# A change to a kernel

A Trainium2 kernel in Tile for eight cores. Each change is traced through the code before it is run; then its result is given, and at the end why.

## The inputs

From the reference program:

~~~python
D_MODEL = 1024
BATCH = 1
SEQ = 1024
DEPTH = 1
D_MIX = D_MODEL
D_POOL = D_MIX // 2
D_CONV = D_MIX - D_POOL
POOL_WINDOWS = (2, 4, 8, 16)
N_POOL_GROUPS = len(POOL_WINDOWS)
POOL_GROUP = D_POOL // N_POOL_GROUPS
CONV_WIDTH = 31
N_CONV_HEADS = 4
CONV_HEAD = D_CONV // N_CONV_HEADS
D_IN = D_POOL + 2 * D_CONV
N_GROUPS = 4
EXPERTS_PER_GROUP = 8
N_EXPERTS = N_GROUPS * EXPERTS_PER_GROUP
TOP_K_FINE = 2
D_EXPERT = D_MODEL // 2
MOE_BLOCK = 128
D_PLE = 256
LN_EPS = 1e-5
DN_ALPHA = (2 * DEPTH) ** 0.25
DN_BETA = (8 * DEPTH) ** -0.25
kernel_name = "hybrid_pool_conv_hmoe_deepnorm"
_drawn_inputs = setup_float32
def setup_float32(seed: int = 0) -> dict:
    key = jax.random.key(0)
    k = jax.random.split(key, 26)
    f32 = jnp.float32
    nrm = lambda kk, shape, s: jax.random.normal(kk, shape, f32) * s
    L = DEPTH
    return {
        "x": nrm(k[0], (BATCH, SEQ, D_MODEL), 1.0),
        "p": nrm(k[1], (DEPTH, BATCH, SEQ, D_PLE), 1.0),
        "w_in": nrm(k[2], (L, D_MODEL, D_IN), D_MODEL ** -0.5),
        "w_pool_mix": nrm(k[3], (L, N_POOL_GROUPS, POOL_GROUP, POOL_GROUP), POOL_GROUP ** -0.5),
        "pool_scale": 1.0 + nrm(k[4], (L, D_POOL), 0.1),
        "w_dw": nrm(k[5], (L, CONV_WIDTH, D_CONV), CONV_WIDTH ** -0.5),
        "b_dw": nrm(k[6], (L, D_CONV), 0.01),
        "conv_ln_g": 1.0 + nrm(k[7], (L, D_CONV), 0.05),
        "conv_ln_b": nrm(k[8], (L, D_CONV), 0.01),
        "w_out": nrm(k[9], (L, D_MIX, D_MODEL), D_MIX ** -0.5 * DN_BETA),
        "ln1_g": 1.0 + nrm(k[10], (L, D_MODEL), 0.05),
        "ln1_b": nrm(k[11], (L, D_MODEL), 0.01),
        "w_coarse": nrm(k[12], (L, D_MODEL, N_GROUPS), D_MODEL ** -0.5),
        "b_coarse": nrm(k[13], (L, N_GROUPS), 0.01),
        "w_fine": nrm(k[14], (L, D_MODEL, N_EXPERTS), D_MODEL ** -0.5),
        "b_fine": nrm(k[15], (L, N_EXPERTS), 0.01),
        "w_gate": nrm(k[16], (L, N_EXPERTS, D_MODEL, D_EXPERT), D_MODEL ** -0.5),
        "w_up": nrm(k[17], (L, N_EXPERTS, D_MODEL, D_EXPERT), D_MODEL ** -0.5),
        "w_down": nrm(k[18], (L, N_EXPERTS, D_EXPERT, D_MODEL), D_EXPERT ** -0.5 * DN_BETA),
        "ln2_g": 1.0 + nrm(k[19], (L, D_MODEL), 0.05),
        "ln2_b": nrm(k[20], (L, D_MODEL), 0.01),
        "w_ple_proj": nrm(k[21], (L, D_PLE, D_MODEL), D_PLE ** -0.5 * DN_BETA),
        "w_ple_gate": nrm(k[22], (L, D_MODEL, D_MODEL), D_MODEL ** -0.5),
        "ln3_g": 1.0 + nrm(k[23], (L, D_MODEL), 0.05),
        "ln3_b": nrm(k[24], (L, D_MODEL), 0.01),
    }
def setup_float32(seed=0):
    import zlib
    import numpy as np
    out = dict(_drawn_inputs(seed))
    spreads = {}
    factors = {'b_dw': 8.0,
     'conv_ln_g': 3.51,
     'conv_ln_b': 23.682,
     'ln1_b': 4.179,
     'b_coarse': 25.034,
     'b_fine': 25.139,
     'ln2_b': 6.087,
     'ln3_b': 5.698}
    for name, (base, spread) in spreads.items():
        noise = np.random.default_rng([zlib.crc32(name.encode()), seed]).standard_normal(out[name].shape)
        drawn = base * np.exp(spread * noise) if base else spread * noise
        out[name] = __import__('jax').numpy.asarray(drawn.astype(out[name].dtype))
    for name, factor in factors.items():
        out[name] = (out[name] * factor).astype(out[name].dtype)
    return out
def setup_inputs():
    return {k: jnp.asarray(v).astype(jnp.bfloat16) for k, v in setup_float32(0).items()}
~~~

## The kernel

This version passes the check below. Lines that stand in the diff are not repeated here, as marked.

~~~python
import concourse.bass as bass
import concourse.tile as tile
from concourse import mybir
BF = mybir.dt.bfloat16
F32 = mybir.dt.float32
I32 = mybir.dt.int32
U32 = mybir.dt.uint32
ACT = mybir.ActivationFunctionType
ALU = mybir.AluOpType
AX = mybir.AxisListType
ALPHA = 2.0 ** 0.25
EPS = 1e-5
NC = 8
T = 128
HALO = 30
XW = T + HALO
BLK = 16
GROUPS = [list(range(8))]
def input_shard_spec():
    return {"p": (None, None, ("core_a", "core_b", "hbm"), None)}
def kernel(tc, ins, outs):
    nc = tc.nc
    v, s, g, t = nc.vector, nc.scalar, nc.gpsimd, nc.tensor
    out = outs[0]
    sb_cm = tc.sbuf_pool(name="sb", bufs=1)
    ps_cm = tc.psum_pool(name="ps", bufs=1)
    dr_cm = None
    with sb_cm as sb, ps_cm as ps:
        def T_(shape, dt, name, tag=None, bufs=1):
            return sb.tile(shape, dt, name=name, tag=tag or name, bufs=bufs)
        def PA(shape, dt, name):
            return ps.tile(shape, dt, name=name, tag="A", bufs=4)
        def PC(name):
            return ps.tile([128, 512], F32, name=name, tag="C", bufs=4)
        sync_dep = mybir.DependencyInfo(mybir.DependencyClass.Sync, mybir.DependencyReason.DATA)
        chain = []
        def bulk(out, in_, depth=2, after=None):
            i = nc.sync.dma_start(out=out, in_=in_)
            if len(chain) >= depth:
                tc.add_manual_dep(i.ins, chain[-depth].ins.name, sync_dep, reason="bulk load depth")
            if after is not None:
                tc.add_manual_dep(i.ins, after.ins.name, sync_dep, reason="bulk load gate")
            chain.append(i)
            return i
        E = mybir.EngineType
        FIXED = {E.PE, E.DVE, E.Activation, E.Pool, E.SP}
        ms = tc.manual_schedule(engines=FIXED)
        ms.__enter__()
        w_in = ins["w_in"][0]
        win = [T_([128, 8, 512], BF, f"win{j}", tag=f"w3{j}") for j in range(3)]
        def load_win(j, h, eng=None):
            src = w_in[h * 512:(h + 1) * 512, j * 512:(j + 1) * 512].rearrange("(k p) c -> p k c", p=128)
            dst = win[j][:, 4 * h:4 * h + 4]
            if eng is not None:
                eng.dma_start(out=dst, in_=src)
            else:
                nc.sync.dma_start(out=dst, in_=src)
        wdw = T_([31, 512], BF, "wdw", tag="dw")
        nc.scalar.dma_start(out=wdw[:], in_=ins["w_dw"][0])
# ... lines 60 to 67 stand in the diff
        x2 = ins["x"][0]
        nc.sync.dma_start(out=x_sb[:], in_=x2[bass.ds(pid * T, T), :])
        hoff = (pid + 7) % 8
        nc.sync.dma_start(out=xh_sb[:], in_=x2[bass.ds(hoff * T + (T - HALO), HALO), :])
        load_win(2, 1)
        load_win(1, 0)
        load_win(1, 1)
        vec = T_([12, 128], BF, "vec")
        r = 0
        for nm in ("conv_ln_g", "conv_ln_b", "pool_scale"):
            nc.sync.dma_start(out=vec[r:r + 4, :], in_=ins[nm][0].rearrange("(r c) -> r c", c=128))
            r += 4
        load_win(0, 0)
        load_win(0, 1)
        wpm = T_([128, 4, 128], BF, "wpm")
        nc.sync.dma_start(out=wpm[:], in_=ins["w_pool_mix"][0].rearrange("g c d -> c g d"))
        wout = T_([128, 8, 1024], BF, "wout", tag="RC")
# ... lines 85 to 91 stand in the diff
                if j not in part:
                    continue
                dst = T_([128, k, 4096 // k], BF, f"e{le}{j}", tag=f"w{le}{j}")
                lst.append(dst)
                sv = ins[nm][0][bass.ds(pid + 8 * le, 1)].rearrange("o (k p) c -> p (o k) c", p=128)
# ... lines 97 to 118 stand in the diff
        ones = T_([1, 128], BF, "ones")
        v.memset(ones[:], 1.0)
        allones = T_([128, 128], BF, "allones")
        v.memset(allones[:], 1.0)
        aI = T_([128, 2, 128], BF, "aI")
        v.tensor_scalar(aI[:, 0], ident[:], ALPHA, None, ALU.mult)
        v.scalar_tensor_tensor(out=aI[:, 1], in0=ident[:], scalar=ALPHA, in1=aI[:, 0], op0=ALU.mult, op1=ALU.subtract)
        mhalf = T_([128, 1], F32, "mhalf")
        v.memset(mhalf[:], -0.5)
        dum = T_([128, 1], F32, "dum")
        s.activation(dum[:], mhalf[:], ACT.Silu)
        def warm(n):
            wz = PA([128, 4, 128], F32, "wz")
            for _ in range(n):
                t.matmul(wz[:], lhsT=ident[:], rhs=ident[:].unsqueeze(1).to_broadcast([128, 4, 128]), start=True, stop=True)
        cum = T_([128, 128], BF, "cum")
        g.memset(cum[:], 1.0)
        g.affine_select(out=cum[:], in_=cum[:], pattern=[[1, 128]], compare_op=ALU.is_gt, fill=0.0, base=0, channel_multiplier=-1)
        iot_i = T_([128, 32], I32, "iot_i")
        g.iota(iot_i[:], pattern=[[1, 32]], base=-256, channel_multiplier=0)
        tg_i = T_([128, 16], I32, "tg_i")
        g.iota(tg_i[:], pattern=[[1, 16]], base=1, channel_multiplier=0)
        invc = T_([128, 4, 128], F32, "invc", tag="sg", bufs=2)
        def rsqrt(dst, var):
            v.tensor_scalar(dst, var, EPS, None, ALU.add)
            g.tensor_tensor(dst, dst, mhalf[:], ALU.pow)
        warm(4)
        wdwT = T_([128, 4, 31], BF, "wdwT")
        pw = PA([128, 4, 32], BF, "pw")
        for m in range(4):
            t.transpose(pw[:, m, 0:31], wdw[:, m * 128:(m + 1) * 128], ident[0:31, 0:31])
        v.tensor_scalar(wdwT[:], pw[:, :, 0:31], 0.5, None, ALU.mult)
        warm(5)
        diag = [T_([128, 31, 128], BF, f"diag{m}", tag=f"RB{m}") for m in range(4)]
        def diag_pool(m, k0, k1):
            g.affine_select(out=diag[m][:, k0:k1], in_=wdwT[:, m, k0:k1].unsqueeze(2).to_broadcast([128, k1 - k0, 128]),
                            pattern=[[0, k1 - k0], [-1, 128]], compare_op=ALU.is_equal, fill=0.0, base=0, channel_multiplier=1)
        def diag_dve(m, k0, k1):
            v.tensor_tensor(diag[m][:, k0:k1], ident[:].unsqueeze(1).to_broadcast([128, k1 - k0, 128]),
# ... lines 158 to 165 stand in the diff
        v.tensor_scalar(pidf[:, 1:2], pidf[:, 0:1], 0.0, None, ALU.is_gt)
        xT = T_([128, 8, XW], BF, "xT", tag="c2")
        px = [PA([128, 4, 128], BF, "px") for _ in range(2)]
        for k in range(8):
            t.transpose(px[k // 4][:, k % 4], x_sb[:, k * 128:(k + 1) * 128], ident[:])
        v.tensor_copy(xT[:, 0:4, HALO:], px[0][:])
        s.copy(xT[:, 4:8, HALO:], px[1][:])
        pxh = PA([128, 8, 32], BF, "pxh")
        for k in range(8):
            t.transpose(pxh[:, k, 0:HALO], xh_sb[:, k * 128:(k + 1) * 128], ident[0:HALO, 0:HALO])
        v.tensor_scalar(xT[:, :, 0:HALO], pxh[:, :, 0:HALO], pidf[:, 1:2], None, ALU.mult)
        v.scalar_tensor_tensor(out=cum[:], in0=ident[:], scalar=-256.0, in1=cum[:], op0=ALU.mult, op1=ALU.add)
        iot = T_([128, 32], F32, "iot")
        v.tensor_copy(iot[:], iot_i[:])
        tg = T_([128, 16], F32, "tg")
        v.tensor_copy(tg[:], tg_i[:])
        v.tensor_scalar(pidf[:, 0:1], pidf[:, 0:1], 128.0, None, ALU.mult)
        for i, w in enumerate((2, 4, 8, 16)):
            v.tensor_scalar(invc[:, i, 0:16], tg[:], pidf[:, 0:1], float(w), ALU.add, ALU.min)
        v.reciprocal(invc[:, :, 0:16], invc[:, :, 0:16])
        diag_dve(3, 8, 16)
        tb = T_([128, 4, XW], F32, "tb", tag="d2")
        uT = T_([128, 4, XW], BF, "uT", tag="ut")
        up = T_([128, 4, XW], F32, "up", tag="e2")
        def zmm(j):
            pz = [PA([128, XW], F32, f"pz{m}") for m in range(4)]
            for h in range(2):
                for m in range(4):
                    for k in range(4 * h, 4 * h + 4):
                        t.matmul(pz[m][:], lhsT=win[j][:, k, m * 128:(m + 1) * 128], rhs=xT[:, k, :], start=(k == 0), stop=(k == 7))
            return pz
        pm = [PC("pm0"), PC("pm1")]
        for k in range(8):
            for q in range(2):
                t.matmul(pm[k // 4][:, (k % 4) * 128:(k % 4 + 1) * 128], lhsT=xT[:, k, HALO:], rhs=aI[:, q], start=(q == 0 and k % 4 == 0), stop=False)
        pz = zmm(2)
        for m in range(4):
            s.activation(tb[:, m], pz[m][:], ACT.Tanh, scale=0.5)
        pz = zmm(1)
        for m in range(4):
            v.scalar_tensor_tensor(out=uT[:, m], in0=tb[:, m], scalar=1.0, in1=pz[m][:], op0=ALU.add, op1=ALU.mult)
        diag_pool(2, 0, 31)
        diag_dve(3, 16, 31)
        pcs = {}
        st6 = T_([128, 4, 6], F32, "st6")
        mv = T_([128, 4, 2], F32, "mv")
        rs = T_([128, 4], F32, "rs")
# ... lines 213 to 219 stand in the diff
        pl = T_([128, 4, 128], F32, "pl", tag="sg", bufs=2)
        plb = T_([128, 4, 128], BF, "plb", tag="aT", bufs=2)
        def conv(m):
# ... lines 223 to 229 stand in the diff
            rsqrt(rs[:, m:m + 1], mv[:, m, 1:2])
        def head_apply(m):
            v.tensor_scalar(xh[:, m], pcs[m][:, 0:128], mv[:, m, 0:1], rs[:, m:m + 1], ALU.subtract, ALU.mult)
        def head_out(m):
            pt = PA([128, 128], BF, "pt")
            t.transpose(pt[:], xh[:, m], ident[:])
            s.activation(catT[:, 4 + m], pt[:], ACT.Silu, scale=vcol[:, m:m + 1], bias=vcol[:, 4 + m:5 + m])
        def mixmm(k, ns=(0, 1)):
            for n in ns:
                t.matmul(pm[n][:], lhsT=catT[:, k, :], rhs=wout[:, k, n * 512:(n + 1) * 512], start=False, stop=(k == 7))
        conv(0)
        pv = PA([128, 12], BF, "pv")
        t.transpose(pv[:], vec[:], ident[0:12, 0:12])
        v.tensor_copy(vcol[:], pv[:])
        pz = zmm(0)
        for m in range(4):
            s.copy(up[:, m], pz[m][:])
        head_stats(0)
        head_apply(0)
        conv(1)
        v.tensor_add(sa[:, :, 1:], up[:, :, 1:], up[:, :, :XW - 1])
        head_out(0)
        head_stats(1)
        v.tensor_add(s4[:, :, 3:], sa[:, 1:4, 3:], sa[:, 1:4, 1:XW - 2])
        head_apply(1)
        v.tensor_add(s8[:, :, 7:], s4[:, 1:3, 7:], s4[:, 1:3, 3:XW - 4])
        v.tensor_add(s16[:, :, 15:], s8[:, 1:2, 15:], s8[:, 1:2, 7:XW - 8])
        for i, src in enumerate((sa[:, 0], s4[:, 0], s8[:, 0], s16[:, 0])):
            v.tensor_mul(pl[:, i], src[:, HALO:], invc[:, i])
        v.tensor_sub(plb[:], pl[:], up[:, :, HALO:])
        conv(2)
        head_out(1)
        head_stats(2)
        head_apply(2)
        conv(3)
        pp = PA([128, 4, 128], F32, "pp")
        for i in range(4):
            t.matmul(pp[:, i], lhsT=wpm[:, i], rhs=plb[:, i], start=True, stop=True)
        head_out(2)
        v.tensor_tensor(catT[:, 0:4], pp[:], vcol[:, 8:12].unsqueeze(2).to_broadcast([128, 4, 128]), ALU.mult)
        gpk = T_([128, 8], F32, "gpk")
        g.tensor_copy(gpk[:], gbpk[:, 0])
        wrg = T_([128, 8, 36], F32, "wrg", tag="f2")
        g.tensor_tensor(wrg[:], wr[:], gpk[:].unsqueeze(2).to_broadcast([128, 8, 36]), ALU.mult)
        bbc = T_([128, 8, 128], BF, "bbc", tag="d2")
        g.tensor_copy(bbc[:], gbpk[:, 1].unsqueeze(2).to_broadcast([128, 8, 128]))
        wrh = T_([128, 2, 8, 36], BF, "wrh", tag="dw")
        mixmm(4)
        mixmm(5)
        head_stats(3)
        head_apply(3)
        for k in range(4):
            mixmm(k, (0,))
        mixmm(6, (0,))
        mixmm(0, (1,))
        head_out(3)
        v.tensor_copy(wrh[:, 0], wrg[:])
        v.tensor_tensor(wrh[:, 1], wrg[:], wrh[:, 0], ALU.subtract)
        mixmm(1, (1,))
        mixmm(2, (1,))
        mixmm(7, (0,))
# ... lines 291 to 303 stand in the diff
            for n in range(2):
                v.bn_stats(st[:, n], src[n][:])
            return finish_stats(st, mv1, tagp)
        def finish_stats(st, mv1, tagp):
            v.bn_aggr(mv1[:], st[:])
            r1 = T_([128, 2], F32, tagp + "rs")
            rsqrt(r1[:, 0:1], mv1[:, 1:2])
            v.tensor_scalar(r1[:, 1:2], mv1[:, 0:1], r1[:, 0:1], -1.0, ALU.mult, ALU.mult)
            return mv1, r1
        def ln_apply(dst, src, mv1, r1):
            v.tensor_scalar(dst[:, 0:512], src[0][:], mv1[:, 0:1], r1[:, 0:1], ALU.subtract, ALU.mult)
            s.activation(dst[:, 512:1024], src[1][:], ACT.Identity, scale=r1[:, 0:1], bias=r1[:, 1:2])
        mv1, r1 = ln_stats(pm, "l1")
        xb = T_([128, 1024], BF, "xb", tag="i2")
        ln_apply(xb, pm, mv1, r1)
        hb = []
        for n in range(2):
            sl = slice(n * 512, (n + 1) * 512)
            ht = T_([128, 512], F32, "ht", tag="sg", bufs=2)
            hb.append(T_([128, 512], BF, "hb", tag="aT", bufs=2))
            g.tensor_mul(ht[:], xb[:, sl], gb01[:, 0, sl])
            g.tensor_add(hb[n][:], ht[:], gb01[:, 1, sl])
        rbias = T_([128, 36], F32, "rbias")
        v.tensor_copy(rbias[:], pbr[:])
# ... lines 328 to 341 stand in the diff
        v.tensor_reduce(cm[:, 0:1], L[:, 0:4], AX.X, ALU.max)
        ng = T_([128, 4], F32, "ng")
        v.tensor_scalar(ng[:], L[:, 0:4], cm[:, 0:1], -1e30, ALU.is_lt, ALU.mult)
        fm = T_([128, 4, 8], F32, "fm")
        v.tensor_tensor(fm[:], L[:, 4:36].rearrange("p (g j) -> p g j", g=4), ng[:].unsqueeze(2).to_broadcast([128, 4, 8]), ALU.add)
        fmf = fm[:].rearrange("p g j -> p (g j)")
        m8 = T_([128, 8], F32, "m8")
        v.max(m8[:], fmf)
        mask = T_([128, 32], BF, "mask")
        v.tensor_scalar(mask[:], fmf, m8[:, 1:2], None, ALU.is_ge)
        pp_ = PA([128, 32], F32, "ppos")
# ... lines 353 to 369 stand in the diff
        onehot(v, posv, 0, 1)
        s.copy(xs0[:, 0, :, 256:260], pcnt[:].rearrange("p (l S) -> p S l", S=8))
# ... lines 372 to 382 stand in the diff
                for j in range(2):
# ... lines 384 to 428 stand in the diff
            for dst, w in ((pg, wg[le]), (pu, wu[le])):
                for m in range(4):
                    for k in range(8):
                        if b == 0:
                            c = k * 32 + (le % 2) * BLK
                            rhs = xr0[:, le // 2, :, c:c + BLK]
                        else:
                            c = k * 64 + le * BLK
                            rhs = xr1[:, :, c:c + BLK]
                        t.matmul(dst[:, m], lhsT=w[:, k, m * 128:(m + 1) * 128], rhs=rhs, start=(k == 0), stop=(k == 7))
            sg = sb.tile([128, 512], F32, name="sg", tag="sg", bufs=2)
            s.activation(sg[:], pg[:].rearrange("p m c -> p (m c)"), ACT.Silu)
            aT = sb.tile([128, 4, 128], BF, name="aT", tag="aT", bufs=2)
            v.tensor_mul(aT[:].rearrange("p m c -> p (m c)"), sg[:], pu[:].rearrange("p m c -> p (m c)"))
            return aT
        def down(b, le, aT):
            u = b * 4 + le
            for n in range(2):
                py = PC("py")
                for k in range(4):
                    t.matmul(py[:], lhsT=aT[:, k], rhs=wd[le][:, k, n * 512:(n + 1) * 512], start=(k == 0), stop=(k == 3))
                if n == 0:
# ... lines 451 to 503 stand in the diff
            t.transpose(ppt[:, k], pt_sb[:, k * 128:(k + 1) * 128], ident[:])
        v.tensor_scalar(pT[:], ppt[:], 0.5, None, ALU.mult)
        ppj = [PC("ppj0"), PC("ppj1")]
# ... lines 507 to 516 stand in the diff
        warm(9)
        mv2, r2 = ln_stats(pco, "l2")
        xb2 = T_([128, 1024], BF, "xb2", tag="w02")
        ln_apply(xb2, pco, mv2, r2)
        py2 = [PA([128, 4, 128], BF, "py2") for _ in range(2)]
        for k in range(8):
            t.transpose(py2[k // 4][:, k % 4], xb2[:, k * 128:(k + 1) * 128], ident[:])
# ... lines 524 to 530 stand in the diff
                s.activation(yT[:, k], py2[1][:, k - 4], ACT.Identity, scale=sc_, bias=bi_)
        y2 = T_([128, 1024], F32, "y2", tag="w01")
        v.scalar_tensor_tensor(out=y2[:, 0:512], in0=pco[0][:], scalar=mv2[:, 0:1], in1=gb[2][:, 0:512], op0=ALU.subtract, op1=ALU.mult)
        v.scalar_tensor_tensor(out=y2[:, 0:512], in0=y2[:, 0:512], scalar=r2[:, 0:1], in1=gb[3][:, 0:512], op0=ALU.mult, op1=ALU.add)
        s.activation(y2[:, 512:], pco[1][:], ACT.Identity, scale=r2[:, 0:1], bias=r2[:, 1:2])
        g.tensor_mul(y2[:, 512:], y2[:, 512:], gb[2][:, 512:])
        g.tensor_add(y2[:, 512:], y2[:, 512:], gb[3][:, 512:])
        tg2 = T_([128, 1024], F32, "tg2", tag="w11")
        v3 = T_([128, 1024], F32, "v3", tag="w12")
        st3 = T_([128, 4, 6], F32, "st3")
        for q in range(4):
            sl = slice(q * 256, (q + 1) * 256)
            pgt = PA([128, 256], F32, "pgt")
            for k in range(8):
                t.matmul(pgt[:], lhsT=yT[:, k], rhs=wpg[k // 4][:, k % 4, sl], start=(k == 0), stop=(k == 7))
            s.activation(tg2[:, sl], pgt[:], ACT.Tanh, scale=0.5)
            v.scalar_tensor_tensor(out=tg2[:, sl], in0=tg2[:, sl], scalar=1.0, in1=ppj[q // 2][:, (q % 2) * 256:(q % 2 + 1) * 256], op0=ALU.add, op1=ALU.mult)
            v.scalar_tensor_tensor(out=v3[:, sl], in0=y2[:, sl], scalar=ALPHA, in1=tg2[:, sl], op0=ALU.mult, op1=ALU.add)
            v.bn_stats(st3[:, q], v3[:, sl])
        mv3 = T_([128, 2], F32, "mv3")
# ... lines 551 to 565 stand in the diff
~~~

## The check

Each version is built for the chip and then run in the instruction-level simulator with its race detector on. The run must end, and the outputs must be finite and agree with the reference within bounds. A version can fail by a data race, a semaphore race, a deadlock, NaN or inf, wrong values, a read of memory that it has not written, or a refusal by the build. The simulator fills memory that was never written with NaN and refuses most reads of bytes that still belong to an earlier tile. Tile gives a tile its slot at its first write; tiles of one tag take their slots in the order in which the code first writes them, while other ready work may be reordered; a deadlock over slots is found when the kernel is built.

## Change 1, to the kernel above

~~~diff
--- before.py
+++ after.py
@@ -60,8 +60,9 @@
         load_win(2, 0, nc.scalar)
         pidu = T_([128, 1], U32, "pidu")
         nc.scalar.dma_start(out=pidu[:], in_=nc.partition_id_tensor[0:1, 0:1].partition_broadcast(128))
-        rows = T_([1, 512 + 36], BF, "rows", tag="YR")
-        nc.scalar.dma_start(out=rows[:, 0:512], in_=ins["b_dw"][:, :])
+        RW = 2 * 1024
+        rows = T_([1, RW + 512 + 36], BF, "rows", tag="YR")
+        nc.scalar.dma_start(out=rows[:, RW:RW + 512], in_=ins["b_dw"][:, :])
         pid = nc.sync.partition_id()
         x_sb = T_([T, 1024], BF, "x_sb", tag="a2")
         xh_sb = T_([HALO, 1024], BF, "xh_sb", tag="b2")
@@ -85,7 +86,6 @@
         w_out = ins["w_out"][0].rearrange("(k p) c -> p k c", p=128)
         bulk(wout[:, 0:4], w_out[:, 0:4])
         bulk(wout[:, 4:8], w_out[:, 4:8])
-        gb01 = T_([128, 2, 1024], BF, "gb01", tag="V")
         wg, wu, wd = [], [], []
         def load_expert(le, after=None, part=(0, 1, 2)):
             for j, (lst, nm, k) in enumerate(((wg, "w_gate", 8), (wu, "w_up", 8), (wd, "w_down", 4))):
@@ -97,22 +97,29 @@
                 for h in range(2):
                     kk = slice(h * k // 2, (h + 1) * k // 2)
                     bulk(dst[:, kk], sv[:, kk], depth=4, after=after)
-        load_expert(0, part=(0,))
+        load_expert(0)
+        load_expert(1, part=(0, 1))
+        vec2 = T_([16, 128], BF, "vec2")
+        for i, nm in enumerate(("ln2_g", "ln2_b")):
+            nc.sync.dma_start(out=vec2[8 * i:8 * i + 8, :], in_=ins[nm][0].rearrange("(r c) -> r c", c=128))
+        pt_sb = T_([T, 256], BF, "pt_sb", tag="h5a")
+        nc.sync.dma_start(out=pt_sb[:], in_=ins["p"][0, 0])
         wr = T_([128, 8, 36], BF, "wr")
-        nc.sync.dma_start(out=wr[:, :, 0:4], in_=ins["w_coarse"][0].rearrange("(p k) c -> p k c", k=8))
-        nc.sync.dma_start(out=wr[:, :, 4:36], in_=ins["w_fine"][0].rearrange("(p k) c -> p k c", k=8))
         gbpk = T_([128, 2, 8], BF, "gbpk")
-        nc.sync.dma_start(out=gbpk[:, 0], in_=ins["ln1_g"][0].rearrange("(p k) -> p k", k=8))
-        nc.sync.dma_start(out=gbpk[:, 1], in_=ins["ln1_b"][0].rearrange("(p k) -> p k", k=8))
-        nc.sync.dma_start(out=rows[:, 512:516], in_=ins["b_coarse"][:, :])
-        nc.sync.dma_start(out=rows[:, 516:548], in_=ins["b_fine"][:, :])
-        vec2 = T_([32, 128], BF, "vec2")
-        for i, nm in enumerate(("ln1_g", "ln1_b", "ln2_g", "ln2_b")):
-            nc.sync.dma_start(out=vec2[8 * i:8 * i + 8, :], in_=ins[nm][0].rearrange("(r c) -> r c", c=128))
-        for i, nm in enumerate(("ln1_g", "ln1_b")):
-            nc.sync.dma_start(out=gb01[:, i], in_=ins[nm][0].partition_broadcast(128))
-        load_expert(0, part=(1, 2))
-        load_expert(1)
+        small = [
+            (rows[:, RW + 512:RW + 516], ins["b_coarse"][:, :]),
+            (rows[:, RW + 516:RW + 548], ins["b_fine"][:, :]),
+            (rows[:, 0:1024], ins["ln1_g"][:, :]),
+            (rows[:, 1024:2048], ins["ln1_b"][:, :]),
+            (gbpk[:, 0], ins["ln1_g"][0].rearrange("(p k) -> p k", k=8)),
+            (gbpk[:, 1], ins["ln1_b"][0].rearrange("(p k) -> p k", k=8)),
+            (wr[:, :, 0:4], ins["w_coarse"][0].rearrange("(p k) c -> p k c", k=8)),
+            (wr[:, :, 4:36], ins["w_fine"][0].rearrange("(p k) c -> p k c", k=8)),
+        ]
+        def load_small(n):
+            for o, i in small[:n]:
+                nc.gpsimd.dma_start(out=o, in_=i)
+            del small[:n]
         ident = T_([128, 128], BF, "ident")
         g.memset(ident[:], 1.0)
         g.affine_select(out=ident[:], in_=ident[:], pattern=[[-1, 128]], compare_op=ALU.is_equal, fill=0.0, base=0, channel_multiplier=1)
@@ -158,8 +165,11 @@
                             wdwT[:, m, k0:k1].unsqueeze(2).to_broadcast([128, k1 - k0, 128]), ALU.mult)
         for i, w in enumerate((2, 4, 8, 16)):
             g.memset(invc[:, i], 1.0 / w)
+        load_small(3)
         diag_pool(0, 0, 31)
+        load_small(3)
         diag_pool(1, 0, 31)
+        load_small(2)
         diag_dve(3, 0, 8)
         pidf = T_([128, 2], F32, "pidf")
         v.tensor_copy(pidf[:, 0:1], pidu[:])
@@ -213,7 +223,7 @@
         xh = T_([128, 4, 128], BF, "xh", tag="aT", bufs=2)
         catT = T_([128, 8, 128], BF, "catT", tag="i2")
         vcol = T_([128, 12], F32, "vcol")
-        vcol2 = T_([128, 32], F32, "vcol2")
+        vcol2 = T_([128, 16], F32, "vcol2")
         sa = T_([128, 4, XW], F32, "sa", tag="f2")
         sall = T_([128, 6, XW], F32, "sall", tag="B2")
         s4, s8, s16 = sall[:, 0:3], sall[:, 3:5], sall[:, 5:6]
@@ -223,7 +233,7 @@
             pcs[m] = PC("pc")
             for k in range(31):
                 t.matmul(pcs[m][:, 0:128], lhsT=uT[:, m, k:k + 128], rhs=diag[m][:, k], start=(k == 0), stop=False)
-            t.matmul(pcs[m][:, 0:128], lhsT=ones[:], rhs=rows[:, m * 128:(m + 1) * 128], start=False, stop=True)
+            t.matmul(pcs[m][:, 0:128], lhsT=ones[:], rhs=rows[:, RW + m * 128:RW + (m + 1) * 128], start=False, stop=True)
         def head_stats(m):
             v.bn_stats(st6[:, m], pcs[m][:, 0:128])
             v.bn_aggr(mv[:, m], st6[:, m])
@@ -291,13 +301,28 @@
         mixmm(3, (1,))
         mixmm(6, (1,))
         mixmm(7, (1,))
+        CW = 256 + 8
+        xs0 = T_([128, 2, 8, CW], BF, "xs0", tag="RB0")
+        xs1 = T_([128, 8, 512], BF, "xs1", tag="RB1")
+        xr0 = T_([128, 2, 8, CW], BF, "xr0", tag="RB2")
+        xr1 = T_([128, 8, 512], BF, "xr1", tag="RB3")
+        g.memset(xs0[:, :, :, 256:], 0.0)
+        cc_cm = tc.collective(replica_groups=GROUPS, shared_outs=[xr0[:], xr1[:]], sems=3, stream="d")
+        cc = cc_cm.__enter__()
         pbr = PA([128, 36], F32, "pbr")
         for k in range(8):
             t.matmul(pbr[:], lhsT=bbc[:, k], rhs=wr[:, k], start=(k == 0), stop=False)
-        t.matmul(pbr[:], lhsT=ones[:], rhs=rows[:, 512:548], start=False, stop=True)
-        pv2 = PA([128, 32], BF, "pv2")
-        t.transpose(pv2[:], vec2[:], ident[0:32, 0:32])
-        warm(8)
+        t.matmul(pbr[:], lhsT=ones[:], rhs=rows[:, RW + 512:RW + 548], start=False, stop=True)
+        gb01 = T_([128, 2, 1024], BF, "gb01", tag="V")
+        gb = [gb01[:, 0], gb01[:, 1]] + [T_([128, 1024], BF, f"gb{i}")[:] for i in range(2, 6)]
+        def gbcast(i, n):
+            pb = PA([128, 512], F32, "pb")
+            t.matmul(pb[:], lhsT=ones[:], rhs=rows[:, i * 1024 + n * 512:i * 1024 + (n + 1) * 512], start=True, stop=True)
+            s.copy(gb[i][:, n * 512:(n + 1) * 512], pb[:])
+        for n in range(2):
+            for i in range(2):
+                gbcast(i, n)
+        warm(4)
         def ln_stats(src, tagp):
             st = T_([128, 2, 6], F32, tagp + "st")
             mv1 = T_([128, 2], F32, tagp + "mv")
@@ -328,14 +353,15 @@
         ph = [PA([128, 4, 128], BF, "ph") for _ in range(2)]
         for k in range(8):
             t.transpose(ph[k // 4][:, k % 4], xb[:, k::8], ident[:])
+        warm(1)
         hT = T_([128, 8, 128], BF, "hT", tag="d2")
         v.tensor_copy(hT[:, 0:4], ph[0][:])
         s.copy(hT[:, 4:8], ph[1][:])
-        v.tensor_copy(vcol2[:], pv2[:])
         pr = PA([128, 36], F32, "pr")
         for k in range(8):
             for q in range(2):
                 t.matmul(pr[:], lhsT=hT[:, k], rhs=wrh[:, q, k], start=(q == 0 and k == 0), stop=(q == 1 and k == 7))
+        warm(3)
         L = T_([128, 36], F32, "L")
         v.tensor_add(L[:], pr[:], rbias[:])
         cm = T_([128, 2], F32, "cm")
@@ -353,17 +379,12 @@
         t.matmul(pp_[:], lhsT=cum[:], rhs=mask[:], start=True, stop=True)
         pcnt = PA([128, 32], F32, "pcnt")
         t.matmul(pcnt[:], lhsT=allones[:], rhs=mask[:], start=True, stop=True)
+        warm(1)
         oh = T_([128, 2, 2, 8, 2, BLK], BF, "oh", tag="e2")
         posv = pp_[:].rearrange("p (h l S) -> p h S l", S=8, h=2)
         def onehot(eng, src, b, h):
             eng.tensor_tensor(oh[:, b, h], src[:, h].unsqueeze(3).to_broadcast([128, 8, 2, BLK]),
                             iot[:, b * BLK:(b + 1) * BLK].unsqueeze(1).unsqueeze(1).to_broadcast([128, 8, 2, BLK]), ALU.is_equal)
-        CW = 256 + 8
-        xs0 = T_([128, 2, 8, CW], BF, "xs0", tag="RB0")
-        xs1 = T_([128, 8, 512], BF, "xs1", tag="RB1")
-        xr0 = T_([128, 2, 8, CW], BF, "xr0", tag="RB2")
-        xr1 = T_([128, 8, 512], BF, "xr1", tag="RB3")
-        g.memset(xs0[:, :, :, 256:], 0.0)
         ys = T_([128, 8, 1024], BF, "ys", tag="RC")
         yr = T_([128, 8, 1024], BF, "yr", tag="YR")
         onehot(v, posv, 0, 0)
@@ -372,11 +393,8 @@
         pos = T_([128, 32], F32, "pos")
         s.copy(pos[:], pp_[:])
         poss = pos[:].rearrange("p (h l S) -> p h S l", S=8, h=2)
-        def send(xs_, xr_, nm):
-            with tc.collective(replica_groups=GROUPS, shared_outs=[xr_], sems=1, stream=nm) as cc:
-                inc = cc.remote_dma_broadcast_einops(xr_, xs_, remote_sem=cc.sems[0], rearrange="R P S F -> S P R F")
-                cc.wait_inc(cc.sems[0], inc, acquire=[xr_])
-                return cc.last_trigger
+        def send(i, xs_, xr_):
+            return cc.remote_dma_broadcast_einops(xr_, xs_, remote_sem=cc.sems[i], rearrange="R P S F -> S P R F")
         for h in range(2):
             for k2 in range(4):
                 pd = PA([128, 2, 8, 32], F32, "pd")
@@ -384,45 +402,11 @@
                     k = 2 * k2 + j
                     t.matmul(pd[:, j], lhsT=hb[k // 4][:, (k % 4) * 128:(k % 4 + 1) * 128], rhs=oh[:, 0, h].rearrange("p S l a -> p (S l a)"), start=True, stop=True)
                 (v.tensor_copy if k2 % 2 else s.copy)(xs0[:, h, :, k2 * 64:(k2 + 1) * 64].rearrange("p S (k c) -> p k S c", k=2), pd[:])
-            trig = send(xs0[:, h], xr0[:, h], f"d{h}")
-        load_expert(2, trig)
-        onehot(v, poss, 1, 0)
-        onehot(v, poss, 1, 1)
-        for k in range(8):
-            pd = PA([128, 2, 8, 32], F32, "pd")
-            t.matmul(pd[:], lhsT=hb[k // 4][:, (k % 4) * 128:(k % 4 + 1) * 128], rhs=oh[:, 1].rearrange("p h S l a -> p (h S l a)"), start=True, stop=True)
-            (v.tensor_copy if k % 2 else s.copy)(xs1[:, :, k * 64:(k + 1) * 64].rearrange("p S (h c) -> p h S c", h=2), pd[:])
-        trig = send(xs1[:], xr1[:], "d2")
-        load_expert(3, trig)
-        pt_sb = T_([T, 256], BF, "pt_sb", tag="h5a")
-        nc.sync.dma_start(out=pt_sb[:], in_=ins["p"][0, 0])
-        gb = [gb01[:, 0], gb01[:, 1]]
-        for i, nm in enumerate(("ln2_g", "ln2_b", "ln3_g", "ln3_b")):
-            gb.append(T_([128, 1024], BF, f"gb{i + 2}"))
-            bulk(gb[i + 2][:], ins[nm][0].partition_broadcast(128), depth=4)
-        cmx = T_([1, 4], F32, "cmx")
-        v.tensor_reduce(cmx[:], xr0[0:1, 0, :, 256:260].rearrange("p R l -> p l R"), AX.X, ALU.max)
-        cmi = T_([1, 4], I32, "cmi")
-        v.tensor_copy(cmi[:], cmx[:])
-        dd = T_([128, 2, 36], F32, "dd")
-        v.tensor_scalar(dd[:, 0, 0:4], L[:, 0:4], cm[:, 0:1], None, ALU.subtract)
-        v.tensor_scalar(dd[:, 0, 4:36], fmf, m8[:, 0:1], None, ALU.subtract)
-        s.activation(dd[:, 0], dd[:, 0], ACT.Tanh, scale=0.5)
-        v.tensor_scalar(dd[:, 1], dd[:, 0], -1.0, 1.0, ALU.mult, ALU.add)
-        v.reciprocal(dd[:, 1], dd[:, 1])
-        v.scalar_tensor_tensor(out=dd[:, 0], in0=dd[:, 0], scalar=1.0, in1=dd[:, 1], op0=ALU.add, op1=ALU.mult)
-        sc = T_([128, 4], F32, "sc")
-        v.tensor_reduce(sc[:, 0:1], dd[:, 0, 0:4], AX.X, ALU.add)
-        wm = T_([128, 32], F32, "wm")
-        v.scalar_tensor_tensor(out=wm[:], in0=dd[:, 0, 4:36], scalar=1.0, in1=mask[:], op0=ALU.mult, op1=ALU.mult, accum_out=sc[:, 1:2])
-        v.tensor_mul(sc[:, 2:3], sc[:, 0:1], sc[:, 1:2])
-        v.reciprocal(sc[:, 3:4], sc[:, 2:3])
-        v.tensor_scalar(wm[:], wm[:], sc[:, 3:4], None, ALU.mult)
-        ohw = T_([128, 8, 2, 2, 2, BLK], BF, "ohw", tag="a2")
-        wmv = wm[:].rearrange("p (h l S) -> p h S l", S=8, h=2)
-        for b in range(2):
-            for h in range(2):
-                g.tensor_tensor(ohw[:, :, b, h], oh[:, b, h], wmv[:, h].unsqueeze(3).to_broadcast([128, 8, 2, BLK]), ALU.mult)
+            inc = send(h, xs0[:, h], xr0[:, h])
+            if h == 0:
+                load_expert(1, cc.last_trigger, part=(2,))
+        for h in range(2):
+            cc.wait_inc(cc.sems[h], inc, acquire=[xr0[:, h]])
         def gateup(b, le):
             pg = PA([128, 4, 128], F32, "pg")
             pu = PA([128, 4, 128], F32, "pu")
@@ -451,53 +435,113 @@
                     v.tensor_copy(ys[:, u, 0:512], py[:])
                 else:
                     s.copy(ys[:, u, 512:1024], py[:])
-        def ysend(b):
-            with tc.collective(replica_groups=GROUPS, shared_outs=[yr[:]], sems=4, stream=f"y{b}") as cc:
-                for l in range(4):
-                    u = b * 4 + l
-                    inc = cc.remote_dma_broadcast_einops(yr[u * BLK:(u + 1) * BLK], ys[:, u], remote_sem=cc.sems[l],
-                                                         rearrange="R (S a) d -> S a R d", sizes={"S": 8, "a": BLK})
-                for l in range(4):
-                    cc.wait_inc(cc.sems[l], inc, acquire=[yr[:]])
+        def ysend(u):
+            return cc.remote_dma_broadcast_einops(yr[u * BLK:(u + 1) * BLK], ys[:, u], remote_sem=cc.sems[u],
+                                                  rearrange="R (S a) d -> S a R d", sizes={"S": 8, "a": BLK})
+        def second(le):
+            with tc.If((flags // (2 ** le)) % 2 > 0):
+                down(1, le, gateup(1, le))
         aT = gateup(0, 0)
+        onehot(v, poss, 1, 0)
+        onehot(v, poss, 1, 1)
+        for k in range(8):
+            pd = PA([128, 2, 8, 32], F32, "pd")
+            t.matmul(pd[:], lhsT=hb[k // 4][:, (k % 4) * 128:(k % 4 + 1) * 128], rhs=oh[:, 1].rearrange("p h S l a -> p (h S l a)"), start=True, stop=True)
+            (v.tensor_copy if k % 2 else s.copy)(xs1[:, :, k * 64:(k + 1) * 64].rearrange("p S (h c) -> p h S c", h=2), pd[:])
+        inc = send(2, xs1[:], xr1[:])
+        cc.wait_inc(cc.sems[2], inc, acquire=[xr1[:]])
+        cc_cm.__exit__(None, None, None)
+        load_expert(2, cc.last_trigger)
+        load_expert(3)
+        cmx = T_([1, 4], F32, "cmx")
+        v.tensor_reduce(cmx[:], xr0[0:1, 0, :, 256:260].rearrange("p R l -> p l R"), AX.X, ALU.max)
+        v.tensor_scalar(cmx[:, 0:4], cmx[:, 0:4], float(BLK), None, ALU.is_gt)
+        for l in range(1, 4):
+            v.scalar_tensor_tensor(out=cmx[:, 0:1], in0=cmx[:, l:l + 1], scalar=float(2 ** l), in1=cmx[:, 0:1], op0=ALU.mult, op1=ALU.add)
+        cmi = T_([1, 1], I32, "cmi")
+        v.tensor_copy(cmi[:], cmx[:, 0:1])
+        dd = T_([128, 2, 36], F32, "dd")
+        v.tensor_scalar(dd[:, 0, 0:4], L[:, 0:4], cm[:, 0:1], None, ALU.subtract)
+        v.tensor_scalar(dd[:, 0, 4:36], fmf, m8[:, 0:1], None, ALU.subtract)
+        s.activation(dd[:, 0], dd[:, 0], ACT.Tanh, scale=0.5)
+        v.tensor_scalar(dd[:, 1], dd[:, 0], -1.0, 1.0, ALU.mult, ALU.add)
+        v.reciprocal(dd[:, 1], dd[:, 1])
+        v.scalar_tensor_tensor(out=dd[:, 0], in0=dd[:, 0], scalar=1.0, in1=dd[:, 1], op0=ALU.add, op1=ALU.mult)
+        sc = T_([128, 4], F32, "sc")
+        v.tensor_reduce(sc[:, 0:1], dd[:, 0, 0:4], AX.X, ALU.add)
+        wm = T_([128, 32], F32, "wm")
+        v.scalar_tensor_tensor(out=wm[:], in0=dd[:, 0, 4:36], scalar=1.0, in1=mask[:], op0=ALU.mult, op1=ALU.mult, accum_out=sc[:, 1:2])
+        v.tensor_mul(sc[:, 2:3], sc[:, 0:1], sc[:, 1:2])
+        v.reciprocal(sc[:, 3:4], sc[:, 2:3])
+        v.tensor_scalar(wm[:], wm[:], sc[:, 3:4], None, ALU.mult)
+        ohw = T_([128, 8, 2, 2, 2, BLK], BF, "ohw", tag="a2")
+        wmv = wm[:].rearrange("p (h l S) -> p h S l", S=8, h=2)
+        for b in range(2):
+            for h in range(2):
+                g.tensor_tensor(ohw[:, :, b, h], oh[:, b, h], wmv[:, h].unsqueeze(3).to_broadcast([128, 8, 2, BLK]), ALU.mult)
         r1a = T_([128, 2], F32, "r1a")
         v.tensor_scalar(r1a[:], r1[:], ALPHA, None, ALU.mult)
         v1 = [T_([128, 512], F32, "v10", tag="c2"), T_([128, 512], F32, "v11", tag="f2")]
         for n in range(2):
             s.activation(v1[n][:], pm[n][:], ACT.Identity, scale=r1a[:, 0:1], bias=r1a[:, 1:2])
         WcT = T_([128, 8, 128], BF, "WcT", tag="b2")
-        prev = aT
         bhl = T_([128, 2, 1024], BF, "bhl", tag="B2")
-        for le in range(1, 4):
-            aT = gateup(0, le)
-            if le == 1:
-                pwt = PA([128, 8, 128], BF, "pwt")
-                for R in range(8):
-                    t.transpose(pwt[:, R], ohw[:, R].rearrange("p b h l a -> p (b h l a)"), ident[:])
-                v.tensor_copy(WcT[:], pwt[:])
-            down(0, le - 1, prev)
-            prev = aT
-            if le == 2:
-                for n in range(2):
-                    sl = slice(n * 512, (n + 1) * 512)
-                    g.tensor_mul(v1[n][:], v1[n][:], gb01[:, 0, sl])
-                    v.scalar_tensor_tensor(out=v1[n][:], in0=gb01[:, 1, sl], scalar=ALPHA, in1=v1[n][:], op0=ALU.mult, op1=ALU.add)
-                    s.copy(bhl[:, 0, sl], v1[n][:])
-                    g.tensor_sub(bhl[:, 1, sl], v1[n][:], bhl[:, 0, sl])
-                g.memset(ys[:, 4:8], 0.0)
-        down(0, 3, prev)
+        g.memset(ys[:, 4:8], 0.0)
+        for n in range(2):
+            g.tensor_mul(v1[n][:], v1[n][:], gb01[:, 0, n * 512:(n + 1) * 512])
+        a1 = gateup(0, 1)
+        for n in range(2):
+            sl = slice(n * 512, (n + 1) * 512)
+            v.scalar_tensor_tensor(out=v1[n][:], in0=gb01[:, 1, sl], scalar=ALPHA, in1=v1[n][:], op0=ALU.mult, op1=ALU.add)
+            s.copy(bhl[:, 0, sl], v1[n][:])
+            g.tensor_sub(bhl[:, 1, sl], v1[n][:], bhl[:, 0, sl])
+        flags = nc.values_load(cmi[0:1, 0:1], engines=(E.PE, E.DVE, E.Activation), min_val=0, max_val=15)
+        pwt = PA([128, 8, 128], BF, "pwt")
+        for R in range(8):
+            t.transpose(pwt[:, R], ohw[:, R].rearrange("p b h l a -> p (b h l a)"), ident[:])
+        v.tensor_copy(WcT[:], pwt[:])
+        down(0, 0, aT)
+        cc_cm = tc.collective(replica_groups=GROUPS, shared_outs=[yr[:]], sems=8, stream="y")
+        cc = cc_cm.__enter__()
+        ysend(0)
+        a2 = gateup(0, 2)
+        down(0, 1, a1)
+        ysend(1)
+        second(0)
+        ysend(4)
+        second(1)
+        ysend(5)
+        down(0, 2, a2)
+        ysend(2)
+        second(2)
+        ysend(6)
         wpg = [T_([128, 4, 1024], BF, f"wpg{h}", tag=f"RB{h}") for h in range(2)]
-        wpp = T_([128, 2, 1024], BF, "wpp", tag="V")
         wpgv = ins["w_ple_gate"][0].rearrange("(k p) c -> p k c", p=128)
         for h in range(2):
-            bulk(wpg[h][:], wpgv[:, 4 * h:4 * h + 4], depth=2)
-        bulk(wpp[:], ins["w_ple_proj"][0].rearrange("(k p) c -> p k c", p=128))
-        ysend(0)
-        cnts = [nc.values_load(cmi[0:1, l:l + 1], engines=(E.PE, E.DVE, E.Activation), min_val=0, max_val=128) for l in range(4)]
-        for le in range(4):
-            with tc.If(cnts[le] > BLK):
-                down(1, le, gateup(1, le))
-        ysend(1)
+            for q in range(2):
+                bulk(wpg[h][:, 2 * q:2 * q + 2], wpgv[:, 4 * h + 2 * q:4 * h + 2 * q + 2], depth=3)
+        wpp = T_([128, 2, 1024], BF, "wpp", tag="V")
+        bulk(wpp[:], ins["w_ple_proj"][0].rearrange("(k p) c -> p k c", p=128), depth=3)
+        for i, nm in enumerate(("ln2_g", "ln2_b", "ln3_g", "ln3_b")):
+            bulk(gb[i + 2], ins[nm][0].partition_broadcast(128), depth=3)
+        a3 = gateup(0, 3)
+        pv2 = PA([128, 16], BF, "pv2")
+        t.transpose(pv2[:], vec2[:], ident[0:16, 0:16])
+        v.tensor_copy(vcol2[:], pv2[:])
+        pco = [PC("pco0"), PC("pco1")]
+        for n in range(2):
+            for q in range(2):
+                t.matmul(pco[n][:], lhsT=ident[:], rhs=bhl[:, q, n * 512:(n + 1) * 512], start=(q == 0), stop=False)
+        down(0, 3, a3)
+        ysend(3)
+        second(3)
+        inc = ysend(7)
+        for u in range(8):
+            cc.wait_inc(cc.sems[u], inc, acquire=[yr[:]])
+        cc_cm.__exit__(None, None, None)
+        oa = [T_([128, 8, 512], BF, f"oa{n}", tag=f"RB{2 + n}") for n in range(2)]
+        cc_cm = tc.collective(replica_groups=GROUPS, shared_outs=[oa[0][:], oa[1][:]], sems=2, stream="o")
+        cc = cc_cm.__enter__()
         pT = T_([128, 2, 128], BF, "pT", tag="dw")
         ppt = PA([128, 2, 128], BF, "ppt")
         for k in range(2):
@@ -507,10 +551,6 @@
         for n in range(2):
             for k in range(2):
                 t.matmul(ppj[n][:], lhsT=pT[:, k], rhs=wpp[:, k, n * 512:(n + 1) * 512], start=(k == 0), stop=(k == 1))
-        pco = [PC("pco0"), PC("pco1")]
-        for n in range(2):
-            for q in range(2):
-                t.matmul(pco[n][:], lhsT=ident[:], rhs=bhl[:, q, n * 512:(n + 1) * 512], start=(q == 0), stop=False)
         for n in range(2):
             for R in range(8):
                 t.matmul(pco[n][:], lhsT=WcT[:, R], rhs=yr[:, R, n * 512:(n + 1) * 512], start=False, stop=(R == 7))
@@ -524,7 +564,7 @@
         warm(5)
         yT = T_([128, 8, 128], BF, "yT", tag="w10")
         for k in range(8):
-            sc_, bi_ = vcol2[:, 16 + k:17 + k], vcol2[:, 24 + k:25 + k]
+            sc_, bi_ = vcol2[:, k:k + 1], vcol2[:, 8 + k:9 + k]
             if k < 4:
                 v.tensor_scalar(yT[:, k], py2[0][:, k], sc_, bi_, ALU.mult, ALU.add)
             else:
@@ -551,15 +591,17 @@
         mv3, r3 = finish_stats(st3, mv3, "l3")
         x3 = T_([128, 1024], F32, "x3", tag="w20")
         ob = T_([128, 1024], BF, "ob", tag="w21")
-        C3 = 640
+        C3 = 512
         v.scalar_tensor_tensor(out=x3[:, 0:C3], in0=v3[:, 0:C3], scalar=mv3[:, 0:1], in1=gb[4][:, 0:C3], op0=ALU.subtract, op1=ALU.mult)
         v.scalar_tensor_tensor(out=ob[:, 0:C3], in0=x3[:, 0:C3], scalar=r3[:, 0:1], in1=gb[5][:, 0:C3], op0=ALU.mult, op1=ALU.add)
         s.activation(x3[:, C3:], v3[:, C3:], ACT.Identity, scale=r3[:, 0:1], bias=r3[:, 1:2])
         g.tensor_mul(x3[:, C3:], x3[:, C3:], gb[4][:, C3:])
         g.tensor_add(ob[:, C3:], x3[:, C3:], gb[5][:, C3:])
+        for n in range(2):
+            inc = cc.remote_dma_broadcast_einops(oa[n][:], ob[:, n * 512:(n + 1) * 512], remote_sem=cc.sems[n], repeat="R p f -> S p R f")
+        for n in range(2):
+            cc.wait_inc(cc.sems[n], inc, acquire=[oa[n][:]])
+        cc_cm.__exit__(None, None, None)
+        for n in range(2):
+            nc.sync.dma_start(out=out[0].rearrange("(r p) f -> p r f", p=128)[:, :, n * 512:(n + 1) * 512], in_=oa[n][:])
         ms.__exit__(None, None, None)
-        oa = T_([128, 8, 1024], BF, "oa", tag="RC")
-        with tc.collective(replica_groups=GROUPS, shared_outs=[oa[:]], sems=1, stream="o") as cc:
-            inc = cc.remote_dma_broadcast_einops(oa[:], ob[:], remote_sem=cc.sems[0], repeat="R p f -> S p R f")
-            cc.wait_inc(cc.sems[0], inc, acquire=[oa[:]])
-        nc.sync.dma_start(out=out[0].rearrange("(r p) f -> p r f", p=128), in_=oa[:])
~~~

### Trace

1. The diff in order.
- `rows` grows to `[1, 2596]` bf16 (tag YR); b_dw moves to offset `RW` = 2048.
- `gb01` (tag V) is declared later. `load_expert(0)` and `load_expert(1, part=(0, 1))` move early. `vec2` shrinks to 16 rows, and `pt_sb` (h5a) moves early.
- The `small` list (rows, gbpk, wr) is loaded on the gpsimd queue by `load_small(3)`, `(3)`, `(2)`.
- `vcol2` shrinks to 16 columns; the conv bias index moves by `RW`.
- xs0, xs1, xr0, xr1 (RB0 to RB3) are declared earlier, and one collective "d" with 3 semaphores opens.
- `gbcast` fills `gb01` through PSUM tag A; the `warm` calls change.
- `send` no longer waits; both h waits follow the loop.
- `gateup(0, 0)` now precedes the second onehot pair, the `xs1` dispatch and its send.
- `cmx` becomes a bit mask and `flags` replaces `cnts`. The expert loop is unrolled, with collective "y" on 8 semaphores.
- `gb[2..5]`, wpg and wpp loads move; `pco` starts before `down(0, 3)`. The output goes through `oa[0]`, `oa[1]` (RB2, RB3) and collective "o", 2 semaphores.

2. `rows`. b_dw fills 2048:2560, read as `rows[:, RW + m * 128:...]`. b_coarse fills 2560:2564 and b_fine 2564:2596, read as `RW + 512:RW + 548`. ln1_g fills 0:1024 and ln1_b 1024:2048, and `gbcast` reads `i * 1024 + n * 512`, so i=1, n=1 ends at 2048. All bytes read have a writer under the same tile, and 548 + 2048 = 2596 matches the shape.

3. `load_small`. Eight entries, and 3 + 3 + 2 = 8 calls empty the list. `gbpk` is written before `g.tensor_copy(gpk[:], gbpk[:, 0])`, and `wr` before `wrg`. Plain copies are legal on the gpsimd queue.

4. `vec2`. Rows 0:8 hold ln2_g and 8:16 ln2_b. `pv2` is `[128, 16]`, the identity is 16x16, and the reads are `vcol2[:, k:k + 1]` and `vcol2[:, 8 + k:9 + k]`. `v.tensor_copy(vcol2[:], pv2[:])` stands before yT. The indices agree.

5. `gbcast` and the PSUM slots. pbr holds one A slot, and four `pb` of 512 fp32 (one bank each) pass through. If the last `pb` needed pbr's slot, it would wait on `v.tensor_copy(rbias[:], pbr[:])`. The DVE work printed before that copy (statistics and apply from `pm`) needs no `gb01`, so no cycle forms. K=1 operands `ones` and `rows` are both bf16.

6. Collective "d". `send(0)`, `send(1)` and `send(2)` use semaphores 0, 1, 2. The first two waits follow both sends, and one `inc` serves both. The wait for `xr0` precedes `gateup(0, 0)`, which reads `xr0[:, 0]`; `xr1` is acquired after `send(2)`. Semaphores are distinct per transfer.

7. The moved `gateup(0, 0)` and tag aT. Question: does its output have a slot when it is first written? Users of this tag, all with `bufs=2`: plb, xh, then `hb.append(T_([128, 512], BF, "hb", tag="aT", bufs=2))` twice, then `aT = sb.tile([128, 4, 128], BF, name="aT", tag="aT", bufs=2)`, in the same pool `sb`.
- After the LN1 section the two slots hold hb[0] and hb[1].
- Their readers are the first dispatch, `lhsT=hb[k // 4]...` with `oh[:, 0, h]`, and the second dispatch with `oh[:, 1]`, 8 trips: k=0..3 read hb[0], k=4..7 read hb[1].
- Before the change the whole second dispatch stood ahead of `aT = gateup(0, 0)`, so both hb tiles were finished when aT was written. Now the second dispatch stands behind it.

8. The orders involved, engine by engine. The body stands inside `tc.manual_schedule(engines=FIXED)` with FIXED naming PE, DVE, Activation, Pool and SP; these engines are taken to keep the order in which the code writes their work.
- PE: gateup(0, 0) matmuls, then the pd matmuls of the second dispatch.
- DVE: `v.tensor_mul(aT[:]..., sg[:], pu[:]...)`, then `onehot(v, poss, 1, 0)`, `onehot(v, poss, 1, 1)`.
- The DVE `tensor_mul` is aT's first write, so it needs a slot. hb[0] comes free only after the pd matmul at k=3 of the second dispatch; hb[1] only after k=7.
- That pd matmul at k=0 already reads `rhs=oh[:, 1]`, written by the two onehots.
- The onehots are DVE instructions behind the `tensor_mul`.

The cycle is: aT's write waits for hb[0]'s release, which waits for the pd matmuls, which wait for `oh[:, 1]`, which waits behind aT's write in DVE order.

9. Could anything break the cycle? The Trainium skill has VectorE as a strict FIFO queue, so the onehots cannot pass a blocked `tensor_mul` at run time. Only a builder that reorders DVE despite the manual schedule would escape it. Another free slot is not available: `bufs=2` and both hb tiles have pending readers whatever the release rule picks. Earlier tiles plb and xh do not matter, as they are already dead. PE does not block at gateup itself: pg and pu take two A slots and the onehots' absence is what stops pd. The cycle does not depend on data or timing.

10. Tag sg beside it: ht twice, then gateup's `sg`; ht's readers are the `g.tensor_add(hb[n][:], ht[:], ...)` calls, done before the first dispatch. That tag is free of the problem, which leaves aT alone.

11. Later places, briefly. In the unrolled experts: aT and a1 live, then `down(0, 0, aT)` precedes a2; `down(0, 1, a1)` precedes `second(0)`, whose gateup takes the other slot beside a2. `second(2)` follows `down(0, 2, a2)`, and `second(3)` follows `down(0, 3, a3)`. Two slots suffice there.

12. Tag C: pm0 and pm1 are last read by the `v1` activations, which precede the first `py`. pco takes two slots, and down(0, 3) and second(3) rotate on the other two before ppj takes them. No shortage.

13. Tag V: `wpp` is loaded after the last gb01 reads (the `v1` products). RB2 and RB3: `oa` is used after the last gateup reads of xr0, gateup(0, 3), and of xr1, second(3). `cmx`: bits fold to at most 1 + 2 + 4 + 8 = 15, matching `max_val=15`, and `flags` is loaded before the first `second(0)` call. These hold.

14. Weighing. The one fault found is the slot cycle of tag aT, met as the schedule is built, before any value or race could be observed; on the written order it is certain. The remaining doubt is only whether the manual schedule really pins DVE order, since free reordering would let the onehots run first. The forecast is a deadlock over the slots of tag aT.

Verdict before the run: it deadlocks (chance of passing: 8 in 100).

### Result

The version deadlocked.

~~~text
concourse.bass_interp.DeadlockException: Deadlock detected!
Tile aT_843 (needed by I-844, InstTensorTensor from kernel.py::426) is waiting for a slot of tag 'aT' (without tag= or offset=, a tile's tag is its name) of pool 'sb' (bufs=2); all of that tag's slots are held by hb_665, hb_669.
If the tiles on a line above must be live at the same time, raise bufs= for their tag or give some of them another tag.
Core 0, ins I-845, InstTensorTensor from kernel.py::386 deadlocked waiting for instruction I-844, InstTensorTensor from kernel.py::426 to start in instruction I-845
Core 0, ins I-846, InstTensorTensor from kernel.py::386 deadlocked waiting for instruction I-845, InstTensorTensor from kernel.py::386 to start in instruction I-846
Core 0, ins I-848, InstMatmult from kernel.py::449 deadlocked waiting for instruction I-846, InstTensorTensor from kernel.py::386 to complete in instruction I-848
Core 0, ins I-848, InstMatmult from kernel.py::449 deadlocked waiting for instruction I-845, InstTensorTensor from kernel.py::386 to complete in instruction I-848
Core 0, ins I-849, InstTensorCopy from kernel.py::450 deadlocked waiting for instruction I-848, InstMatmult from kernel.py::449 to complete in instruction I-849
Core 0, ins I-851, InstMatmult from kernel.py::449 deadlocked waiting for instruction I-848, InstMatmult from kernel.py::449 to start in instruction I-851
Core 0, ins I-852, InstTensorCopy from kernel.py::450 deadlocked waiting for instruction I-851, InstMatmult from kernel.py::449 to complete in instruction I-852
Core 0, ins I-852, InstTensorCopy from kernel.py::450 deadlocked waiting for instruction I-
~~~

## Trying a fix

Step 7 found the fault and step 8 the cycle. I-844, InstTensorTensor, needs tile aT_843 while hb_665 and hb_669 hold both slots; I-845 and I-846 are the onehots behind it, and I-848 is the pd matmul waiting on both. Tag dw is dead from wrh to pT and can hold the first aT.

~~~diff
--- before.py
+++ after.py
@@ -423,5 +423,8 @@
             sg = sb.tile([128, 512], F32, name="sg", tag="sg", bufs=2)
             s.activation(sg[:], pg[:].rearrange("p m c -> p (m c)"), ACT.Silu)
-            aT = sb.tile([128, 4, 128], BF, name="aT", tag="aT", bufs=2)
+            if b == 0 and le == 0:
+                aT = sb.tile([128, 4, 128], BF, name="aT", tag="dw", bufs=1)
+            else:
+                aT = sb.tile([128, 4, 128], BF, name="aT", tag="aT", bufs=2)
             v.tensor_mul(aT[:].rearrange("p m c -> p (m c)"), sg[:], pu[:].rearrange("p m c -> p (m c)"))
             return aT
~~~

The first aT takes 1024 bytes per partition in the dw slot, which wrh already sizes at 1152, so no space is added. wrh is last read by the router matmuls, ahead on PE, and pT comes after down(0, 0). The next aT is a1, behind the whole second dispatch. The risk is a fault in the collectives or the unrolled experts that the deadlock hid, or a left-out user of dw. Chance of passing: 75 in 100.

The patched version passed the check.

The run confirms that the first `aT` fits in tag `dw` and that no fault hidden behind the deadlock shows in the check; the patched version was not run on a chip. The patch cures the fault: the write no longer needs a slot of the hb tiles. `gateup(0, 0)` stays ahead of the second dispatch, no part of the change is given up, and no other printed place needs the same mend. No other printed line needs `dw` meanwhile, and the run met no conflict.

## Why change 1 failed

The deciding rule is in the check's description: a tile gets its slot at its first write. The manual schedule keeps this write in its place in DVE order. Before the change tag `aT` was safe because the whole second dispatch stood ahead of `gateup(0, 0)`, so both hb tiles were dead by then. The build stops while the instructions are being ordered, so no program exists and nothing reaches a chip.

The trace in hindsight. The forecast was right, by the right cause; steps 7 and 8 decided it, and both hold. Step 8 assumed that the manual schedule keeps DVE in written order, and steps 9 and 14 left that open; the message settles it, since I-845 waits for I-844 to start. The trace named no second fault. Steps 11 to 13 concern later lines, at which the failing build had not arrived. The patched version passed with steps 12 and 13 untouched. It moves the first `aT` out of tag `aT`, so its run does not test step 11's count for that tile beside `a1`.

To carry over. When a call that first writes a tile is moved up in a fixed-order schedule, list the tiles then holding its tag's slots. Check that a slot is free, or that the tile whose slot it takes can finish all its uses first: none of them may stand behind that write on its engine, or wait, directly or through other engines, for an instruction that does.
